# A change to a kernel

A Trainium2 kernel in Tile. Each change is traced through the code before it is run; then its result is given, and at the end why.

## The inputs

From the reference program:

~~~python
D_MODEL = 1024
BATCH = 1
SEQ = 512
DEPTH = 2
N_MIXERS = 2
N_HEADS = 16
HEAD_DIM = D_MODEL // N_HEADS
Q_BLOCK = 128
SSM_GROUP = 16
N_GROUPS = D_MODEL // SSM_GROUP
STATE = 64
D_FF = ((8 * D_MODEL // 3 + 127) // 128) * 128
CONV_W = 3
N_ATTN = (DEPTH + 1) // 2
N_SSM = DEPTH // 2
EPS = 1e-6
DT_MIN = 1e-3
DT_MAX = 1e-1
kernel_name = "hybrid_stickbreak_s5_convffn_adaln"
_drawn_inputs = setup_inputs
def setup_inputs(seed: int = 0) -> dict:
    key = jax.random.key(seed)
    ks = iter(jax.random.split(key, 40))
    nrm = lambda shape, std: jax.random.normal(next(ks), shape, jnp.float32) * std
    D, G, P, H, F = D_MODEL, N_GROUPS, STATE, SSM_GROUP, D_FF
    n_idx = jnp.arange(P, dtype=jnp.float32)
    inp = {}
    inp["x"] = nrm((BATCH, SEQ, D), 1.0)
    inp["c"] = nrm((BATCH, D), 1.0)
    inp["norm_mix"] = 1.0 + nrm((DEPTH, D), 0.02)
    inp["norm_ffn"] = 1.0 + nrm((DEPTH, D), 0.02)
    inp["w_mod"] = nrm((DEPTH, D, 6 * D), 0.5 * D ** -0.5)
    inp["b_mod"] = nrm((DEPTH, 6 * D), 0.02)
    inp["w_qkv"] = nrm((N_ATTN, D, 3 * D), D ** -0.5)
    inp["w_o_attn"] = nrm((N_ATTN, D, D), D ** -0.5)
    inp["w_in_ssm"] = nrm((N_SSM, D, D), D ** -0.5)
    inp["a_re"] = -0.5 + nrm((N_SSM, G, P), 0.01)
    inp["a_im"] = math.pi * n_idx + nrm((N_SSM, G, P), 0.01)
    inp["log_dt"] = jax.random.uniform(next(ks), (N_SSM, G), jnp.float32,
                                       math.log(DT_MIN), math.log(DT_MAX))
    inp["b_re"] = nrm((N_SSM, G, P, H), (2 * H) ** -0.5)
    inp["b_im"] = nrm((N_SSM, G, P, H), (2 * H) ** -0.5)
    inp["c_re"] = nrm((N_SSM, G, H, P), (2 * P) ** -0.5 * 4.0)
    inp["c_im"] = nrm((N_SSM, G, H, P), (2 * P) ** -0.5 * 4.0)
    inp["d_skip"] = nrm((N_SSM, D), 1.0)
    inp["w_glu"] = nrm((N_SSM, D, D), D ** -0.5)
    inp["b_glu"] = nrm((N_SSM, D), 0.02)
    inp["w_o_ssm"] = nrm((N_SSM, D, D), D ** -0.5)
    inp["w_up"] = nrm((DEPTH, D, 2 * F), D ** -0.5)
    inp["conv_w"] = nrm((DEPTH, CONV_W, 2 * F), CONV_W ** -0.5)
    inp["conv_b"] = nrm((DEPTH, 2 * F), 0.02)
    inp["w_down"] = nrm((DEPTH, F, D), F ** -0.5)
    inp["norm_out"] = 1.0 + nrm((D,), 0.02)
    inp["w_fin"] = nrm((D, 2 * D), 0.5 * D ** -0.5)
    inp["b_fin"] = nrm((2 * D,), 0.02)
    return inp
def setup_inputs(seed=0):
    import zlib
    import numpy as np
    out = dict(_drawn_inputs(seed))
    spreads = {}
    factors = {'norm_mix': 8.0,
     'norm_ffn': 7.087,
     'a_re': 64.0,
     'b_im': 2.688,
     'c_im': 2.677,
     'b_glu': 64.0,
     'conv_b': 7.45,
     'norm_out': 8.333,
     'b_re': 2.978,
     'c_re': 2.949,
     'b_fin': 2.902}
    for name, (base, spread) in spreads.items():
        noise = np.random.default_rng([zlib.crc32(name.encode()), seed]).standard_normal(out[name].shape)
        drawn = base * np.exp(spread * noise) if base else spread * noise
        out[name] = __import__('jax').numpy.asarray(drawn.astype(out[name].dtype))
    for name, factor in factors.items():
        out[name] = (out[name] * factor).astype(out[name].dtype)
    return out
~~~

## The kernel

This version passes the check below. Parts that the changes do not touch are left out, as marked.

~~~python
import math
from contextlib import ExitStack, contextmanager
import concourse.bass as bass
import concourse.tile as tile
from concourse import mybir
F32 = mybir.dt.float32
F32R = mybir.dt.float32r
BF16 = mybir.dt.bfloat16
I32 = mybir.dt.int32
AF = mybir.ActivationFunctionType
ALU = mybir.AluOpType
PSUM = bass.MemoryType.PSUM
DRAM = bass.MemoryType.DRAM
P = 128
T = 512
D = 1024
KD = D // P
F = 2816
NF = F // P
NH = 16
HD = 64
NG = 64
NPAIR = NG // 2
GROUPS = (8, 8, 6)
CH = 8
NC = T // CH
EPS = 1e-6
NW = 5
MIDK = 1
STATK = 0
HEADK = 6
HEADS = (1, 2)
HEADB = (3, 2)
HEADW = (4, 8, 11, 13)
UPRE = 12
NACC = 6
NIDLE = (5, 2, 2, 8, 4)
USTG = (6, 7)
BGU = 2
PACE = 6.0
NHOLD = 2
APIN = 7
FILL = (7, 8, 13, 16)
FILL0 = (8, 10, 12, 14)
FILL7 = (6, 9, 12, 15)
TST = (0, 2, 3)
FINK = 5
FINV = 1
FINA = 8
FINS = 8
FINT = 1
FINL = 1
FORD = (0, 1, 2, 3, 4, 5, 6, 7)
FINC = 512
NGLU = 5
NU = 4
NPRE = 3
KPRE = 5
NWT = 4
MIDN = 2
TAIL = 3
QK = 'kq'
BGA = 3
ZM = ((1, 0), (1, 1), (3, 0), (3, 1))
OMB = 9
TAUX = 7
_COLS = [("c0", KD), ("norm_mix", 2 * KD), ("norm_ffn", 2 * KD), ("b_mod", 96), ("norm_out", KD),
         ("b_fin", 16), ("b_glu", KD), ("conv_w", 2 * 3 * 2 * NF), ("conv_b", 2 * 2 * NF),
         ("d_skip", KD), ("log_dt", NPAIR), ("a_re", NPAIR), ("a_im", NPAIR)]
_OFF = {}
# ... lines 71 to 74 left out
NSMALL = _n
NMOD = _OFF["conv_w"]
OUT_SHAPE = (2, D * T // 2)
def trunk(tc, I, out, tap=lambda *a: None):
    with ExitStack() as ctx:
        _trunk(ctx, tc, I, out, tap)
def _trunk(ctx, tc, I, out, tap):
    nc = tc.nc
    V, S, G, PE, SP = nc.vector, nc.scalar, nc.gpsimd, nc.tensor, nc.sync
    def pool(name, bufs=1, **kw):
        return ctx.enter_context(tc.tile_pool(name=name, bufs=bufs, **kw))
# ... lines 86 to 93 left out
    def bank(p=None, name="ps"):
        p = p or mm
        return p.tile([P, 512], F32, tag="b", name=name)
    x = [xp.tile([P, T], F32, tag=f"x{k}", name=f"x{k}") for k in range(KD)]
    small = cp.tile([P, NSMALL], F32, tag="small", name="small")
    consts = cp.tile([P, 272], F32, tag="consts", name="consts")
    gctx = ExitStack()
    gvp = gctx.enter_context(tc.tile_pool(name="gemv", bufs=1, side="right"))
    cact = gvp.tile([P, D], F32, tag="cact", name="cact")
    crow = wp.tile([P, D], F32, tag="wraw", bufs=3, name="crow")[0:1, :]
    SP.dma_start(crow, I["c"])
    crows = wp.tile([P, D], F32, tag="wraw", bufs=3, name="crows")
# ... lines 106 to 110 left out
    ones = cp.tile([P, P], F32, tag="ones", name="ones")
    V.memset(ones, 1.0)
    V.memset(crows, 0.0)
    epst = cp.tile([P, 1], F32, tag="epst", name="epst")
    V.memset(epst, EPS)
    maskb = cp.tile([P, T], BF16, tag="maskb", name="maskb")
    def sm(name, i=0, n=KD):
        o = _OFF[name] + i
        return small[:, o:o + n]
    pin = {"head": []}
    line = {}
    def follow(eng, fn):
        with tc.issue_after(line[eng].ins) if eng in line else ExitStack():
            line[eng] = fn()
        return line[eng]
    def load_w(src, n=D, name="w", own=None, lined=False):
        raw = wp.tile([P, D], F32, tag="wraw", bufs=3, name=name + "_r")
# ... lines 128 to 135 left out
        if own:
            wh, wl = (own.tile([P, D], F32R, tag=name + g, name=name + g) for g in ("_h", "_l"))
        else:
            wh = wp.tile([P, D], F32R, tag="wH", bufs=NW, name=name + "_h")
            wl = wp.tile([P, D], F32R, tag="wL", bufs=NW, name=name + "_l")
# ... lines 141 to 145 left out
    def mm3(ps, lhs, rhs, start, stop, pinned=False):
        (ah, al), (bh, bl) = lhs, rhs
        ins = PE.matmul(ps, ah, bh, start=start, stop=False)
        if pinned:
            tc.keep_in_program_order(ins)
        PE.matmul(ps, ah, bl, start=False, stop=False)
        PE.matmul(ps, al, bh, start=False, stop=stop)
    def head_w(srcs, nm):
        hx = ExitStack()
        own = hx.enter_context(tc.tile_pool(name=f"hw{nm}", bufs=1, side="right", reuse_waits="tile"))
        return hx, [load_w(src, name=f"{nm}{q}", own=own if q < 2 else None) for q, src in enumerate(srcs)]
    def wk(w, k):
        if isinstance(w[0], list):
            return tuple(half[k // 4][:, k % 4 * P:(k % 4 + 1) * P] for half in w)
        return w[0][:, k * P:(k + 1) * P], w[1][:, k * P:(k + 1) * P]
    raw = cp.tile([P, 112], F32, tag="modraw", name="modraw")
    mod = cp.tile([P, 112], F32, tag="mod", name="mod")
    G.memset(raw, 0.0)
    def gemv_step(col, pinned=True, w=None, load=True, lined=False, queue=SP):
        if w is None:
            w = gvp.tile([P, D], F32, tag="wg", bufs=2, name=f"wg{col}")
        if load:
            queue.dma_start(w, I["w_modT"][col * P:(col + 1) * P, :])
        mul = lambda: V.scalar_tensor_tensor(w, w, 1.0, cact, ALU.mult, ALU.mult, accum_out=raw[:, col:col + 1])
        ins = follow("V", mul) if lined else mul()
        if pinned and not lined:
            tc.keep_in_program_order(ins)
    def gemv_fin(col, n=KD):
        b = sm("b_mod", col, n) if col < 96 else sm("b_fin", col - 96, n)
        V.tensor_tensor(mod[:, col:col + n], raw[:, col:col + n], b, ALU.add)
    def mcol(l, v, j):
        return l * 48 + v * 8 + j
# ... lines 178 to 182 left out
    def bg(n, pinned=True, lined=False, queue=SP):
        while n > 0 and bgq:
            c, f = bgq.pop(0)
            if c is None:
                gemv_fin(f)
            else:
                gemv_step(c, pinned, lined=lined, queue=queue)
                n -= 1
        if bgq and bgq[0][0] is None:
            gemv_fin(bgq.pop(0)[1])
    def scale_of(name, l, base):
        a = cp.tile([P, KD], F32, tag=f"A{name}{l}", name=f"A{name}{l}")
        V.scalar_tensor_tensor(a, mod[:, base:base + KD], 1.0, sm(name, l * KD), ALU.add, ALU.mult)
        return a
    HALF = (slice(0, T // 2), slice(T // 2, T))
    FULL = slice(0, T)
    def new_acc():
        return np_.tile([P, T], F32, tag="acc", bufs=1, name="acc")
    def acc_sq(acc, k, cr=FULL):
        if k == 0:
            S.activation(acc[:, cr], x[0][:, cr], AF.Square)
        else:
            sq = np_.tile([P, T], F32, tag="sq", bufs=2, name="sq")
            S.activation(sq[:, cr], x[k][:, cr], AF.Square)
            V.tensor_tensor(acc[:, cr], acc[:, cr], sq[:, cr], ALU.add)
    def rstd_new(acc):
        return dict(acc=acc, ps=bank(aux, "stat"), dg=np_.tile([P, T], F32, tag="dg", bufs=1, name="dg"), bc={})
    def pe_pin(ins):
        tc.keep_in_program_order(ins)
    def sqrt_table():
        warm = np_.tile([P, 64], F32, tag="warm", bufs=1, name="warm")[:, 0:1]
        tc.keep_in_program_order(S.activation(warm, ones[:, 0:1], AF.Sqrt))
    def rstd_y(R, cr, pinned=False, more=(), between=lambda: None):
# ... lines 216 to 225 left out
        v, sd, y, t = (np_.tile([P, 4], F32, tag=g, bufs=2, name=g)[:, :t1 - t0] for g in ("nv", "nsd", "ny", "ntm"))
# ... lines 227 to 233 left out
    def rstd_stat(R, cr, pinned=False):
        t0, t1 = cr.start // P, cr.stop // P
        dg = R["dg"]
        y = rstd_y(R, cr, pinned)
        for i in range(t0, t1):
            ins = V.tensor_scalar(dg[:, i * P:(i + 1) * P], ident, y[:, i - t0:i - t0 + 1], None, ALU.mult)
        return ins
    def rstd_bc(R, cr, pl, pinned=False):
        bc = bank(pl, "rbc")
        ins = PE.matmul(bc[:, cr], ones, R["dg"][:, cr], start=True, stop=True)
        if pinned:
            pe_pin(ins)
        R["bc"][cr.start] = bc
    def new_h():
        hh = [hp_.tile([P, T], F32R, tag=f"hH{k}", name=f"hH{k}") for k in range(KD)]
        hl = [hp_.tile([P, T], F32R, tag=f"hL{k}", name=f"hL{k}") for k in range(KD)]
        return hh, hl
    def half_cols(ap, cr):
        return ap.rearrange("p (j c) -> p j c", j=CH)[:, :, cr.start // CH:cr.stop // CH]
    def norm_tile(h, k, bc, a, b, cr=FULL, pinned=False, first=None, mid=None):
        n = cr.stop - cr.start
        t = np_.tile([P, T], F32, tag="nt1", bufs=2, name="nt1")[:, :n]
        u = np_.tile([P, T], F32, tag="nt2", bufs=1, name="nt2")[:, :n]
# ... lines 257 to 289 left out
    def behind_head(pins=None):
        with ExitStack() as st:
            for ins in pin["head"][-1] if pins is None else pins:
                st.enter_context(tc.issue_after(ins.ins))
            yield
    def resid(mt, ps, gate, cr, acc2, perm, lined=False):
        xs, pv = x[mt][:, cr], ps[:, cr]
        if perm:
            xs = xs.rearrange("p (c j) -> p j c", j=CH)
            pv = half_cols(ps, cr)
        add = lambda: V.scalar_tensor_tensor(xs, pv, gate, xs, ALU.mult, ALU.add)
        follow("V", add) if lined else add()
        if acc2 is not None:
            acc_sq(acc2, mt, cr)
    def out_proj(wsrc, rhs, gcol, acc2, nm, tail=TAIL, perm=False, n=D, after=lambda: None, part=(), last=None, head=None, getw=None, step=lambda: None, early={}):
        nk = len(rhs)
        whole = KD - (tail if acc2 is not None else 0)
        lined = getw is not None
        getw = getw or (lambda mt: early[mt] if mt in early else load_w(wsrc(mt), n=n, name=f"{nm}{mt}"))
        def cols(ap, cr):
            return half_cols(ap, cr) if perm and cr != FULL else ap[:, cr]
        def run(ps, w, cr, mid={}, k0=0, pinned=False):
            for k in range(k0, nk):
                if k in mid:
                    mid[k]()
                mm3(cols(ps, cr), wk(w, k), (cols(rhs[k][0], cr), cols(rhs[k][1], cr)), k == 0, k == nk - 1, k in mid or pinned)
        def gate(mt):
            return mod[:, gcol + mt:gcol + mt + 1]
        part = list(part)
        if not part:
            for mt in range(NHOLD):
                w, ps = getw(mt), bank(name=f"{nm}{mt}")
                for k in range(nk - 1):
                    mm3(ps, wk(w, k), rhs[k], k == 0, False, True)
                part.append((w, ps, nk - 1))
        for mt in range(whole):
            if mt < len(part):
                w, ps, k0 = part[mt]
            else:
                w, ps, k0 = getw(mt), bank(name=f"{nm}{mt}"), 0
            run(ps, w, FULL, k0=k0, pinned=mt < len(part))
            step()
            resid(mt, ps, gate(mt), FULL, acc2, perm, lined)
            after()
        ws = [(mt, getw(mt), bank(name=f"{nm}{mt}")) for mt in range(whole, KD)]
        if acc2 is None:
            return None
# ... lines 337 to 339 left out
        R = rstd_new(acc2)
# ... lines 341 to 357 left out
    def up_src(l, i, s):
        r = (l * 2 * NF + 2 * i + s) * P
        return I["w_up"][r:r + P, :]
    def ffn(l, R, prep=None, last=None, hook=lambda: None):
# ... lines 362 to 365 left out
        with ExitStack() as fc:
            fp = fc.enter_context(tc.tile_pool(name=f"ffn{l}", bufs=1, reuse_waits="tile"))
# ... lines 368 to 374 left out
            def split_next(lined=True):
                if todo:
                    src, n, nm = todo.pop(0)
                    made.append(load_w(src, n=n, name=nm, lined=lined))
            def take():
                if not made:
                    split_next(False)
                return made.pop(0)
            def conv(i, s, ps):
                mt = s * NF + i
                ca = fp.tile([P, T], F32, tag=f"ca{s}", bufs=2, name=f"ca{s}")
                cw = _OFF["conv_w"] + l * 3 * 2 * NF + mt
                cb = _OFF["conv_b"] + l * 2 * NF + mt
                tapw = [small[:, cw + q * 2 * NF:cw + q * 2 * NF + 1] for q in range(3)]
                follow("S", lambda: S.activation(ca, ps, AF.Identity, bias=small[:, cb:cb + 1], scale=tapw[2]))
                for q in (1, 2):
                    follow("V", lambda: V.scalar_tensor_tensor(ca[:, q:], ps[:, :T - q], tapw[2 - q], ca[:, q:], ALU.mult, ALU.add))
                return ca
            def unit_out(i, j, pss, nxt=lambda: None):
                cg = conv(i, 0, pss[0])
                nxt()
                m = bank(aux if i < 2 else mm, "gm") if prep else fp.tile([P, T], F32, tag="gm", bufs=1, name="gm")
# ... lines 397 to 401 left out
                gh = fp.tile([P, T], F32R, tag=f"gH{j}", name=f"gH{i}")
                gl = fp.tile([P, T], F32R, tag=f"gL{j}", name=f"gL{i}")
# ... lines 404 to 409 left out
            def pace(us):
                credit[0] += us
                while credit[0] >= PACE:
                    credit[0] -= PACE
                    step()
# ... lines 415 to 444 left out
                def after():
                    if l == 0 and gi < 2:
                        bg(1, lined=True)
                    pace(5.4)
# ... lines 449 to 460 left out
    def attention(acc):
        with ExitStack() as av_, ExitStack() as ac:
            vp = av_.enter_context(tc.tile_pool(name="attnv", bufs=1, reuse_waits="tile"))
            otile = lambda i, nm: vp.tile([P, T], F32, tag=f"o{i}", name=nm)
            wgs = vp.tile([P, 4, D], F32, tag="vn", name="wgs")
            def wload(v, k):
                c = mcol(0, v, k)
                pe_pin(SP.dma_start(wgs[:, (2 * k + 1 - v) % 4, :], I["w_modT"][c * P:(c + 1) * P, :]))
# ... lines 469 to 472 left out
            a = cp.tile([P, KD], F32, tag="Amix0", name="Amix0")
            def loads(k):
                for v in (1, 0):
                    wload(v, k)
                raw = wp.tile([P, D], F32, tag="wraw", bufs=3, name=f"wv{k}_r")
                pin["load"] = SP.dma_start(raw, I["w_v"][k * P:(k + 1) * P, :])
                pe_pin(pin["load"])
                return raw
            def high(k):
                w = [wp.tile([P, D], F32R, tag=f"w{g.upper()}", bufs=NW, name=f"wv{k}_{g}") for g in "hl"]
                pe_pin(S.activation(w[0], raws[k], AF.Copy))
                return w
            def gv_mul(v, k):
                gemv_step(mcol(0, v, k), True, wgs[:, (2 * k + 1 - v) % 4, :], False)
            def gv(v, k):
                gv_mul(v, k)
                gv_act(v, k)
            def gv_act(v, k):
                c = mcol(0, v, k)
                pe_pin(S.activation(mod[:, c:c + 1], raw[:, c:c + 1], AF.Identity, bias=sm("b_mod", c, 1)))
                if v:
                    gain(k)
            def gain(k):
                wn = sm("norm_mix", k, 1)
                pe_pin(S.activation(a[:, k:k + 1], mod[:, mcol(0, 1, k):mcol(0, 1, k) + 1], AF.Identity, bias=wn, scale=wn))
            def prods(k, w):
                for i in vo:
                    nb, tt = divmod(i, 4)
                    mm3(vb[i], (h[0][k][:, tt * P:(tt + 1) * P], h[1][k][:, tt * P:(tt + 1) * P]),
                        (w[0][:, nb * 512:(nb + 1) * 512], w[1][:, nb * 512:(nb + 1) * 512]), k == 0, k == KD - 1, k == 0)
            R = rstd_new(acc)
            R["bc"] = {0: bank(aux, "rbc"), T // 2: bank(name="rbc")}
            rb = np_.tile([P, T], F32, tag="sq", bufs=2, name="rb")
            raw0 = wp.tile([P, D], F32, tag="wraw", bufs=3, name="wv0_r")
# ... lines 507 to 509 left out
            wv0 = [wp.tile([P, D], F32R, tag=f"w{g.upper()}", bufs=NW, name=f"wv0_{g}") for g in "hl"]
# ... lines 511 to 516 left out
            def dg(cr):
                for i in range(cr.start // P, cr.stop // P):
                    dst = R["dg"][:, i * P:(i + 1) * P]
                    if cr.start:
                        G.tensor_scalar(dst, ident, y[:, i:i + 1], 0.0, ALU.mult, ALU.add)
                    else:
                        pe_pin(S.activation(dst, ident, AF.Copy, scale=y[:, i:i + 1]))
            def rbc(cr):
                pe_pin(PE.matmul(R["bc"][cr.start][:, cr], ones, R["dg"][:, cr], start=True, stop=True))
            def high0(q):
                cs = slice(q * 512, (q + 1) * 512)
                pe_pin(S.activation(wv0[0][:, cs], raw0[:, cs], AF.Copy))
            def low0(q):
                cs = slice(q * 512, (q + 1) * 512)
                pe_pin(V.tensor_tensor(wv0[1][:, cs], raw0[:, cs], wv0[0][:, cs].bitcast(F32), ALU.subtract))
            h = new_h()
            nt = np_.tile([P, T], F32, tag="nt1", bufs=2, name="nt1_0")
            af = np_.tile([P, T], F32, tag="nt2", bufs=1, name="nt2_0")
            def norm0(cr):
                pe_pin(V.tensor_tensor(nt[:, cr], x[0][:, cr], R["bc"][cr.start][:, cr], ALU.mult))
            def affine0(cr):
                for dst in (h[0][0], af):
                    pe_pin(S.activation(dst[:, cr], nt[:, cr], AF.Identity, bias=mod[:, 0:1], scale=a[:, 0:1]))
            def rest0(cr):
                pe_pin(V.tensor_tensor(h[1][0][:, cr], af[:, cr], h[0][0][:, cr].bitcast(F32), ALU.subtract))
# ... lines 542 to 546 left out
            def prod0(tiles, terms):
                for i in tiles:
                    nb, tt = divmod(i, 4)
                    for p_, q in terms:
                        pe_pin(PE.matmul(vb[i], h[p_][0][:, tt * P:(tt + 1) * P], wv0[q][:, nb * 512:(nb + 1) * 512], start=p_ == 0 and q == 0, stop=False))
            HI, LO = ((0, 0), (0, 1)), ((1, 0),)
# ... lines 553 to 581 left out
                def mid():
                    nxt[0] = high(k + 1) if k < KD - 1 else None
                    pe_pin(V.tensor_tensor(w[1], raws[k], w[0].bitcast(F32), ALU.subtract))
                    if k < KD - 1:
                        gv(1, k + 1)
# ... lines 587 to 596 left out
            vn = vp.tile([P, 4, D], F32, tag="vn", name="vn")
# ... lines 598 to 605 left out
            warm = np_.tile([P, 64], F32, tag="warm", bufs=1, name="warm")[:, 0:1]
            pe_pin(S.activation(warm, ones[:, 0:1], AF.Sigmoid))
            ap = ac.enter_context(tc.tile_pool(name="attn", bufs=1, reuse_waits="tile"))
            kz = [[ap.tile([P, T], F32R, tag=f"kz{b}{h2}", name=f"kz{b}{h2}") for h2 in range(2)] for b in range(2)]
# ... lines 610 to 621 left out
            def v_diff(i, order):
                nb, tt = divmod(i, 4)
                dst = vn[:, tt, nb * 512:(nb + 1) * 512]
                order("V", lambda: V.tensor_tensor(dst, dst, vs[i], ALU.subtract))
# ... lines 626 to 630 left out
            qkw = {}
            def qk_load(pr, nm, lined=False):
                s = "qk".index(nm)
                qkw[pr, nm] = load_w(I["w_qk"][(2 * pr + s) * P:(2 * pr + s + 1) * P, :], name=f"w{nm}{pr}", lined=lined)
            def proj(pr, todo=None):
                units, r = [], [None, None]
                qk[pr] = r
                order = free if todo is None else follow
                def unit(s, w, ps, k):
                    mm3(ps, wk(w, k), (h[0][k], h[1][k]), k == 0, k == KD - 1, pr > 0)
                    if k == KD - 1:
                        if todo is None:
                            evict(s, ps)
                        else:
                            todo.append(lambda: evict(s, ps))
                def evict(s, ps):
                    lo, hi = slice(0, HD), slice(HD, P)
                    if s:
                        kl = kz[pr % 2]
                        st = [ap.tile([P, T], F32R, tag=g, bufs=2, name=f"{g}{pr}") for g in ("kA", "kB")]
                    else:
                        st = [np_.tile([P, T], F32, tag=g, bufs=2, name=f"q_{g}{pr}").bitcast(F32R) for g in ("sq", "nt1")]
# ... lines 653 to 659 left out
                    r[s] = st + kl if s else st
                for nm in QK:
                    s, w, ps = "qk".index(nm), qkw[pr, nm], bank(name=f"{nm}{pr}")
                    units += [lambda s=s, w=w, ps=ps, k=k: unit(s, w, ps, k) for k in range(KD)]
                return units
            def z_row(pr, i, order=free):
# ... lines 666 to 668 left out
                n = (i + 1) * P
                m = max(n, 2 * P)
                zs = []
                for h2 in range(2):
                    z = bank(mm if (i, h2) in ZM else aux, f"z{pr}_{i}_{h2}")
                    q = qs[h2][:, i * P:(i + 1) * P]
                    pe_pin(PE.matmul(z[:, :m], q, ks[h2][:, :m], start=True, stop=False))
                    pe_pin(PE.matmul(z[:, :m], q, ks[2 + h2][:, :m], start=False, stop=True))
                    zs.append(z)
                for h2 in range(2):
                    om = ap.tile([P, T], F32, tag="om", bufs=OMB, name="om")
                    order("S", lambda: S.activation(om[:, :n], zs[h2][:, :n], AF.Sigmoid, scale=-scale))
                    pin["scan"] = order("V", lambda: V.tensor_tensor_scan(om[:, :n][:, ::-1], om[:, :n][:, ::-1], maskb[:, T - n:][:, ::-1], 1.0, ALU.mult, ALU.max))
                    wts[pr][h2][i] = om
            wT = {}
            def t_grp(pr, gi, order=free):
                js = ((0,), (1,), (2, 3))[gi]
                for h2 in range(2):
                    pt = bank(aux if pr >= TAUX else mm, name=f"t{pr}_{h2}_{gi}")
                    c = 0
                    for j in js:
                        for i in range(j, 4):
                            pe_pin(PE.transpose(pt[:, c:c + P], wts[pr][h2][i][:, j * P:(j + 1) * P], ident))
                            c += P
                    t = ap.tile([P, T], F32, tag="wT", bufs=NWT, name="wT")
                    order("S", lambda: S.activation(t[:, :c], pt[:, :c], AF.Identity, bias=ones[:, 0:1], scale=-1.0))
                    wT[pr, h2, gi] = t
            po = {}
            def av(pr, js, order=free):
                if 0 in js:
                    po[pr] = bank(name=f"o{pr}")
                for j in js:
                    for h2 in range(2):
                        src = wT[pr, h2, min(j, 2)]
                        src = src[:, 256:384] if j == 3 else src[:, :T - j * P]
                        hd = (2 * pr + h2) * HD
                        pe_pin(PE.matmul(po[pr][h2 * HD:(h2 + 1) * HD, j * P:], vn[:, j, hd:hd + HD], src, start=j == 0, stop=j == 3))
                if 3 in js and pr >= 6:
                    S.activation(oh[pr], po[pr], AF.Copy)
                    V.tensor_tensor(ol[pr], po[pr], oh[pr].bitcast(F32), ALU.subtract)
                elif 3 in js:
                    o = otile(pr, f"oT{pr}")
                    order("S", lambda: S.activation(o, po[pr], AF.Copy))
                    tap(f"o{pr}", o)
                    oT[pr] = o
            def window(pr, units, fill=FILL, hooks={}):
                n, done = len(units), 0
                pv = pr - 1
                for st, share in enumerate(fill):
                    want = -(-n * share // 16)
                    for u in units[done:want]:
                        u()
                    done = max(done, want)
                    if pv >= 0:
                        if st == TST[0]:
                            t_grp(pv, 0)
                            t_grp(pv, 1)
                        if st == TST[1]:
                            av(pv, (0, 1))
                            t_grp(pv, 2)
                        if st == TST[2]:
                            av(pv, (2, 3))
                    if pr < 8 and st < 4:
                        z_row(pr, st)
                    if st in hooks:
                        hooks[st]()
                for u in units[done:]:
                    u()
            def wsrc(mt):
                return I["w_oa"][mt * P:(mt + 1) * P, :]
            def middle(pr, gemvs, split, own=lambda k: None):
                todo, pv = [], pr - 1
                units = proj(pr + 1, todo)
                work = lambda q: bg(gemvs[q], lined=True, queue=G)
                def run(a, b):
                    for u in units[a:b]:
                        u()
                run(0, 7)
                work(0)
                split[0]()
                work(1)
                t_grp(pv, 0, follow)
                t_grp(pv, 1, follow)
                z_row(pr, 0, follow)
                run(7, 8)
                z_row(pr, 1, follow)
                work(2)
                todo[0]()
                split[1]()
                run(8, 13)
                own(0)
                av(pv, (0, 1), follow)
                t_grp(pv, 2, follow)
                z_row(pr, 2, follow)
                own(1)
                run(13, 16)
                todo[1]()
                av(pv, (2, 3), follow)
                z_row(pr, 3, follow)
                for k in range(2, KPRE):
                    own(k)
            for pr in range(2):
                for nm in QK:
                    qk_load(pr, nm)
                if pr == 0:
                    todo = []
                    for u in proj(0, todo):
                        u()
                    for i in range(2):
                        v_diff(i, free)
                    for evict in todo:
                        evict()
                    for i in range(2, 8):
                        v_diff(i, follow)
            part = []
            window(0, proj(1), FILL0)
            with behind_head([last_load]):
                bg(BGA, queue=G)
            for nm in QK:
                qk_load(2, nm)
            for pr in range(1, 6):
                middle(pr, (2, 1, 1) if pr > 1 else (0, 1, 1), [lambda nm=nm: qk_load(pr + 2, nm, True) for nm in QK])
            oh, ol = [None] * KD, [None] * KD
            def o_tiles(k):
                oh[k], ol[k] = (hp_.tile([P, T], F32R, tag=f"h{g}{k}", name=f"o{g}{k}") for g in "HL")
            def o_split(k, order=follow):
                o_tiles(k)
                order("S", lambda: S.activation(oh[k], oT[k], AF.Copy))
                order("V", lambda: V.tensor_tensor(ol[k], oT[k], oh[k].bitcast(F32), ALU.subtract))
            def out_w(mt):
                part.append([load_w(wsrc(mt), name=f"wo{mt}", lined=True), None])
            def out_w2():
                out_w(1)
                out_w(2)
            middle(6, (2, 1, 1), [lambda: out_w(0), out_w2], o_split)
            for k in (6, 7):
                o_tiles(k)
            def wo_unit(mt, k):
                if not k:
                    part[mt][1] = bank(name=f"wo{mt}")
                if oh[k] is None:
                    o_split(k)
                mm3(part[mt][1], wk(part[mt][0], k), (oh[k], ol[k]), k == 0, False, APIN < 8)
            def wo_units(ks, mts):
                return [lambda mt=mt, k=k: wo_unit(mt, k) for k in ks for mt in mts]
            window(7, wo_units(range(KPRE), range(3)), FILL7)
            with behind_head([pin["scan"]]):
                bg(4, False)
            early = {mt: load_w(wsrc(mt), name=f"wo{mt}", lined=True) for mt in (3, 4)}
            def half_w(mt, tags):
                early[mt] = load_w(wsrc(mt), name=f"wo{mt}", own=[otile(q, f"wo{mt}_{i}").bitcast(F32R) for i, q in enumerate(tags)])
            window(8, wo_units(range(KPRE, 7), range(3)), hooks={0: lambda: half_w(5, (6, 7, 0, 1)), 2: lambda: half_w(6, (2, 3, 4, 5))})
            ac.close()
            acc2 = new_acc()
            R = out_proj(wsrc, list(zip(oh, ol)), mcol(0, 2, 0), acc2, "wo", part=[(w, ps, 7) for w, ps in part], early=early,
                         head=([up_src(0, q, s) for q in range(2) for s in range(2)], "upo"))
        return R
    sB = dram.tile([8, P, 2, 512], F32, tag="sB", name="sB")
    sC = dram.tile([8, P, 8, P], F32, tag="sC", name="sC")
    sT = dram.tile([8, P, 8, P], F32, tag="sT", name="sT")
    sR = dram.tile([8, P, 2, 256], F32, tag="sR", name="sR")
    sL = dram.tile([2, 8, NPAIR * P], F32, tag="sL", name="sL")
    decay = cp.tile([P, NPAIR], F32, tag="decay", name="decay")
    def ssm_prep(fc):
        pp = fc.enter_context(tc.tile_pool(name="prep", bufs=1, reuse_waits="tile"))
        E = G
        def cmul(orr, oi, ar, ai, br, bi, t1, t2, e=E):
            e.tensor_tensor(t1, ar, br, ALU.mult)
            e.tensor_tensor(t2, ai, bi, ALU.mult)
            e.tensor_tensor(orr, t1, t2, ALU.subtract)
            e.tensor_tensor(t1, ar, bi, ALU.mult)
            e.tensor_tensor(t2, ai, br, ALU.mult)
            e.tensor_tensor(oi, t1, t2, ALU.add)
        def bcast(ap, n):
            return ap.rearrange("p (q o) -> p q o", o=1).to_broadcast([P, ap.shape[1], n])
        def gen():
            pw = pp.tile([P, 2, 9, NPAIR], F32, tag="pw", name="pw")
            npi = pp.tile([P, 9, NPAIR], F32, tag="npi", name="npi")
            fr, fi = (pp.tile([P, NPAIR], F32, tag=g, name=g) for g in ("fr", "fi"))
            tc1 = ExitStack()
            pt_ = tc1.enter_context(tc.tile_pool(name="prept", bufs=1, reuse_waits="tile"))
            def v32(tag, n=NPAIR, dt=F32):
                return pt_.tile([P, n], dt, tag=tag, name=tag)
            def expo(dst, src):
                xx, k, r, p = (v32(f"e{q}") for q in range(4))
                ki = v32("eki", dt=I32)
                MAGIC = 12582912.0
                V.tensor_scalar(xx, src, -87.0, 88.0, ALU.max, ALU.min)
                V.tensor_scalar(k, xx, 1.4426950408889634, MAGIC, ALU.mult, ALU.add)
                V.tensor_scalar(k, k, MAGIC, None, ALU.subtract)
                V.scalar_tensor_tensor(r, k, -0.693145751953125, xx, ALU.mult, ALU.add)
                V.scalar_tensor_tensor(r, k, -1.4286068203094173e-06, r, ALU.mult, ALU.add)
                cs = [1 / 5040, 1 / 720, 1 / 120, 1 / 24, 1 / 6, 0.5, 1.0]
                V.tensor_scalar(p, r, cs[0], None, ALU.mult)
                for c in cs[1:]:
                    V.scalar_tensor_tensor(p, p, c, r, ALU.add, ALU.mult)
                V.tensor_scalar(k, k, 8388608.0, 127.0 * 8388608.0, ALU.mult, ALU.add)
                V.tensor_copy(ki, k)
                V.scalar_tensor_tensor(dst, p, 1.0, ki.bitcast(F32), ALU.add, ALU.mult)
            are, aim = sm("a_re", 0, NPAIR), sm("a_im", 0, NPAIR)
            dt, mag, ph = v32("dt"), v32("mag"), v32("ph")
            expo(dt, sm("log_dt", 0, NPAIR))
            V.tensor_tensor(ph, are, dt, ALU.mult)
            expo(mag, ph)
            yield
            yield
            V.tensor_tensor(ph, aim, dt, ALU.mult)
            NA = 9
            an, k, co, si = (pt_.tile([P, NA, NPAIR], F32, tag=g, name=g) for g in ("an", "sk", "co", "si"))
            for q in range(NA):
                V.tensor_scalar(an[:, q, :], ph, float(1 << q), None, ALU.mult)
            MAGIC = 12582912.0
            V.tensor_scalar(k, an, 0.15915494309189535, MAGIC, ALU.mult, ALU.add)
            V.tensor_scalar(k, k, MAGIC, None, ALU.subtract)
            for c in (-6.28125, -0.0019350051879882812, -3.019916050561233e-07):
                V.scalar_tensor_tensor(an, k, c, an, ALU.mult, ALU.add)
            V.tensor_scalar(an, an, 3.1415925, -3.1415925, ALU.min, ALU.max)
            S.activation(si, an, AF.Sin)
            V.scalar_tensor_tensor(an, an, -1.0, an, ALU.mult, ALU.max)
            V.tensor_scalar(an, an, -1.0, math.pi / 2, ALU.mult, ALU.add)
            S.activation(co, an, AF.Sin)
            V.memset(pw[:, 0, 0, :], 1.0)
            V.memset(pw[:, 1, 0, :], 0.0)
            for q in range(4):
                for ri, u in enumerate((co, si)):
                    V.tensor_tensor(pw[:, ri, 1 << q, :], mag, u[:, q, :], ALU.mult)
                if q < 3:
                    V.tensor_tensor(mag, mag, mag, ALU.mult)
            V.tensor_copy(decay, mag)
            tmp, tmp2 = (pt_.tile([P, 3, NPAIR], F32, tag=g, name=g) for g in ("c1", "c2"))
            for n, base in ((1, 2), (3, 4)):
                m0, m1 = (pw[:, ri, base:base + 1, :].to_broadcast([P, n, NPAIR]) for ri in range(2))
                cmul(pw[:, 0, base + 1:base + 1 + n, :], pw[:, 1, base + 1:base + 1 + n, :], pw[:, 0, 1:1 + n, :], pw[:, 1, 1:1 + n, :], m0, m1, tmp[:, :n, :], tmp2[:, :n, :])
            E.tensor_scalar(npi, pw[:, 1], -1.0, 0.0, ALU.mult, ALU.add)
            den, lr, t1, t2 = v32("den"), v32("lr"), v32("ft1"), v32("ft2")
            V.tensor_scalar(lr, pw[:, 0, 1, :], 1.0, None, ALU.subtract)
            li = pw[:, 1, 1, :]
            V.tensor_tensor(t1, are, are, ALU.mult)
            V.tensor_tensor(t2, aim, aim, ALU.mult)
            V.tensor_tensor(den, t1, t2, ALU.add)
            V.reciprocal(den, den)
            V.tensor_tensor(t1, lr, are, ALU.mult)
            V.tensor_tensor(t2, li, aim, ALU.mult)
            V.tensor_tensor(fr, t1, t2, ALU.add)
            V.tensor_tensor(fr, fr, den, ALU.mult)
            V.tensor_tensor(t1, li, are, ALU.mult)
            V.tensor_tensor(t2, lr, aim, ALU.mult)
            V.tensor_tensor(fi, t1, t2, ALU.subtract)
            V.tensor_tensor(fi, fi, den, ALU.mult)
            yield
            yield
            lf = pt_.tile([P, 2, 8, NPAIR], F32, tag="lf", name="lf")
            lt1, lt2 = (pt_.tile([P, 8, NPAIR], F32, tag=g, name=g) for g in ("lt1", "lt2"))
            f0, f1 = (f.rearrange("p (o q) -> p o q", o=1).to_broadcast([P, 8, NPAIR]) for f in (fr, fi))
            cmul(lf[:, 0, ::-1, :], lf[:, 1, ::-1, :], pw[:, 0, :8, :], pw[:, 1, :8, :], f0, f1, lt1, lt2)
            yield
            yield
            def lf_out():
                pt = bank(aux, "ptl")
                for m in range(4):
                    pe_pin(PE.transpose(pt[:, m * P:(m + 1) * P], lf[:, m // 2, m % 2 * 4:m % 2 * 4 + 4, :].rearrange("p a q -> p (a q)"), ident))
                lt = pt_.tile([P, 4, P], F32, tag="lt", name="lt")
                S.activation(lt.rearrange("p m n -> p (m n)"), pt, AF.Copy)
                SP.dma_start(sL.rearrange("r (s a) (q n) -> (a q) (r s) n", s=2, n=P), lt)
            HP = NPAIR // 2
            for hb in range(2):
                ps_ = slice(hb * HP, (hb + 1) * HP)
                tb = pt_.tile([P, 2, HP, NC], F32, tag="tb", name="tb")
                tt = pt_.tile([P, 2, HP, 32], F32, tag="tt", name="tt")
# ... lines 938 to 952 left out
            pb = tc2.enter_context(tc.tile_pool(name="prepb", bufs=1, reuse_waits="tile"))
            kza = pb.tile([P, 2, 112 + P], F32, tag="kz", name="kz")
            bda = pb.tile([P, 2, 2, 4, 32], F32, tag="bd", name="bd")
            E.memset(kza[:, :, :112], 0.0)
            E.memset(bda, 0.0)
            t1 = pb.tile([P, 4 * 144], F32, tag="t1", name="t1")
            t2 = pb.tile([P, 4 * 144], F32, tag="t2", name="t2")
            bb = pb.tile([P, 2, NPAIR, 16], F32, tag="bb", name="bb")
            ball = pb.tile([P, 2, NPAIR, 16], F32, tag="bl", name="ball")
            for ri in range(2):
                G.dma_start(ball[:, ri].rearrange("p a b -> p (a b)"), I[("b_re", "b_im")[ri]])
            def v3(t):
                return t[:, :512].rearrange("p (q o) -> p q o", o=16)
# ... lines 966 to 969 left out
            def direct(bi, bd, cl):
                pk = bank(aux, f"pk{bi}")
                for ri in range(2):
                    for q in range(4):
                        pe_pin(PE.matmul(pk[q * 32:(q + 1) * 32, :P], bd[:, ri, q, :], cl[:, ri, q, 0:8, :].rearrange("p a h -> p (a h)"), start=ri == 0, stop=ri == 1))
                kz = kza[:, bi % 2, :]
                S.activation(kz[:, 112:], pk[:, :P], AF.Copy)
                V.scalar_tensor_tensor(kz[:, 112:128], delta, sm("d_skip", bi, 1), kz[:, 112:128], ALU.mult, ALU.add)
            def t_out(bi, js):
                kz = kza[:, bi % 2, :]
                for j in js:
                    held(sT[bi].rearrange("(h j) g c -> j g h c", j=8)[j], kz[:, 112 - 16 * j:240 - 16 * j])
            def held(out, in_):
                tc.keep_in_program_order(SP.dma_start(out, in_))
            def load_bl(bi):
                put = held if bi else G.dma_start
                lam = pb.tile([P, 2, 512], F32, tag="lam", name="lam")
                bt = pb.tile([P, 2, 512], F32, tag="bt", name="bt")
                cs = slice(bi * 512, (bi + 1) * 512)
                for ri in range(2):
                    put(lam[:, ri, :], sL[ri, :, cs].rearrange("(o j) x -> o j x", o=1).to_broadcast([16, 8, 512]))
                    put(bt[:, ri, :], I[("b_reT", "b_imT")[ri]][:, cs].rearrange("h (o x) -> h o x", o=1).to_broadcast([16, 8, 512]))
                return lam, bt
            def cl_out(bi, cl):
                for ri in range(2):
                    for g2 in range(2):
                        held(sC[bi, ri * 64:ri * 64 + 64].rearrange("n (q g) c -> g n q c", g=2)[g2],
                             cl[g2 * 64:g2 * 64 + 64, ri, :, 1:, :].rearrange("n q a h -> n q (a h)"))
            owe = None
            nxt = load_bl(0)
            for bi in range(8):
                qs = slice(bi * 4, bi * 4 + 4)
                bl = pb.tile([P, 2, 512], F32, tag="bl", name="bl")
# ... lines 1003 to 1008 left out
                bc = pb.tile([P, 2, 4, 16], F32, tag="bc", name="bc")
# ... lines 1010 to 1012 left out
                cl = pb.tile([P, 2, 4, 9, 16], F32, tag="cl", name="cl")
                def v4(t):
                    return t[:, :4 * 144].rearrange("p (q a h) -> p q a h", q=4, a=9)
                def cpv(ap):
                    v = ap[:, :, qs].rearrange("p a q -> p q a")
                    return v.rearrange("p q (a o) -> p q a o", o=1).to_broadcast([P, 4, 9, 16])
                def cv(ri):
                    return bc[:, ri].rearrange("p q (o h) -> p q o h", o=1).to_broadcast([P, 4, 9, 16])
# ... lines 1021 to 1045 left out
        def step():
            try:
                with behind_head(), behind_head(pin["prep"]):
                    next(g)
                return True
            except StopIteration:
                return False
        return step
    sU = dram.tile([8, CH, P, NC], F32, tag="sU", name="sU")
    sV = dram.tile([T + 1, D], F32, tag="sV", name="sV")
    def ssm(R):
# ... lines 1057 to 1059 left out
        with ExitStack() as zc:
            zp = zc.enter_context(tc.tile_pool(name="ssz", bufs=1, reuse_waits="tile"))
            zf = [zp.tile([P, T], F32, tag=f"z{k}", name=f"z{k}") for k in range(KD)]
            blk = [dict() for _ in range(8)]
            with ExitStack() as sc:
                tp = sc.enter_context(tc.tile_pool(name="sst", bufs=1, reuse_waits="tile"))
                def load_scan(bi):
                    d = blk[bi]
                    d["B"] = tp.tile([P, 2, 512], F32, tag="pB", bufs=2, name="pB")
                    d["R"] = tp.tile([P, 2, 256], F32, tag="pR", bufs=2, name="pR")
                    for g, src in (("B", sB), ("R", sR)):
                        follow("P", lambda: SP.dma_start(d[g].rearrange("p r n -> p (r n)"), src[bi].rearrange("p r n -> p (r n)")))
                def load_out(bi):
                    d = blk[bi]
                    d["T"] = tp.tile([P, 8, P], F32, tag="pT", bufs=2, name="pT")
                    d["C"] = tp.tile([P, 8, P], F32, tag="pC", bufs=2, name="pC")
                    for g, src in (("T", sT), ("C", sC)):
                        follow("P", lambda: SP.dma_start(d[g].rearrange("p r n -> p (r n)"), src[bi].rearrange("p r n -> p (r n)")))
# ... lines 1078 to 1085 left out
                sp = sc.enter_context(tc.tile_pool(name="ssm", bufs=1, reuse_waits="tile"))
                dense = []
                def run(n):
                    for q in range(min(n, len(dense))):
                        dense.pop(0)()
                def mm(*q, **kw):
                    pe_pin(PE.matmul(*q, **kw))
                def u_out(bi, ps):
                    d = blk[bi]
                    ut = sp.tile([P, CH, NC], F32, tag="ut", bufs=2, name="ut")
                    S.activation(ut, ps.rearrange("p (c j) -> p j c", j=CH), AF.Copy)
                    S.dma_start(sU[bi].rearrange("j p c -> p j c"), ut)
                    u = d["u"] = sp.tile([P, 8, NC], F32, tag="u", bufs=NU, name="u")
                    pin["u"] = SP.dma_start(u.rearrange("p g c -> p (g c)"), sU[bi].rearrange("j (h g) c -> h j (g c)", g=8))
# ... lines 1100 to 1103 left out
                rhos = [sp.tile([P, 4, NC], F32, tag=f"rho{q}", name=f"rho{q}") for q in range(2)]
                sts = [sp.tile([P, 8, NC], F32, tag=f"st{q}", name=f"st{q}") for q in range(2)]
# ... lines 1106 to 1108 left out
                def st_scan(bi):
# ... lines 1110 to 1119 left out
                    R = d["R"]
# ... lines 1121 to 1123 left out
                    def tmp(tag, bufs=1):
                        return sp.tile([P, 2, 256], F32, tag=tag, bufs=bufs, name=tag)
# ... lines 1126 to 1141 left out
                def st_out(bi):
                    d = blk[bi]
                    u, st = d["u"], d["st"]
                    py = bank(aux, name=f"py{bi}")
                    for src, tab in ((u, "T"), (st, "C")):
                        for q in range(4):
                            for g2 in range(2):
                                mm(py[g2 * 64:g2 * 64 + 64, q * P:(q + 1) * P], src[:, 2 * q + g2, :], d[tab][:, 2 * q + g2, :],
                                   start=tab == "T" and q == 0, stop=tab == "C" and q == 3)
                    yn = d["yn"] = sp.tile([P, 8, 4, 16], F32, tag="yn", bufs=2, name="yn")
                    S.activation(yn.rearrange("p i q h -> p q i h"), py.rearrange("p (q i h) -> p q i h", q=4, i=8), AF.Copy)
                def st_tr(bi):
                    yn = blk[bi]["yn"]
                    for i in range(4):
                        pe_pin(PE.transpose(pz[:, i * P:(i + 1) * P], yn[:, 2 * i:2 * i + 2].rearrange("p i q h -> p (i q h)"), ident))
                    for i in range(2):
                        for g2 in range(2):
                            S.activation(zf[bi][g2 * 64:g2 * 64 + 64].rearrange("p (a i c) -> p a i c", a=4, i=2)[:, :, i, :],
                                         pz[i * 64:i * 64 + 64].rearrange("p (a g c) -> p a g c", a=4, g=2)[:, :, g2, :], AF.Gelu_apprx_tanh)
                    tap(f"z{bi}", zf[bi])
                def u_units(bi):
                    with behind_head(pin["head"][HEADW[bi - 4]]):
                        w = load_w(I["w_in"][bi * P:(bi + 1) * P, :], name=f"win{bi}")
                    ps = bank(name=f"u{bi}")
                    def unit(k):
                        mm3(ps, wk(w, k), (h[0][k], h[1][k]), k == 0, k == KD - 1, True)
                        if k == KD - 1:
                            u_out(bi, ps)
                    dense.extend(lambda k=k: unit(k) for k in range(KD))
                def glu_units(k):
                    with behind_head([u_loads]):
                        w = load_w(I["w_gluk"][k * P:(k + 1) * P, :], n=NGLU * P, name=f"wglk{k}")
                    S.activation(zh[0][k], zf[k], AF.Copy)
                    V.tensor_tensor(zh[1][k], zf[k], zh[0][k].bitcast(F32), ALU.subtract)
                    dense.extend(lambda mt=mt: mm3(gb[mt], wk(w, mt), (zh[0][k], zh[1][k]), k == 0, k == KD - 1, True) for mt in range(NGLU))
                def glu_w(mt):
                    return load_w(I["w_glu"][(mt - NGLU) * P:(mt - NGLU + 1) * P, :], name=f"wgl{mt}")
# ... lines 1179 to 1216 left out
            gp = zc.enter_context(tc.tile_pool(name="ssg", bufs=1, reuse_waits="tile"))
            gz = []
            for mt in range(KD):
# ... lines 1220 to 1226 left out
                sg = gp.tile([P, T], F32, tag="sg", bufs=2, name="sgl")
                S.activation(sg, ps, AF.Sigmoid, bias=sm("b_glu", mt, 1))
                V.tensor_tensor(sg, sg, zf[mt], ALU.mult)
                gh = gp.tile([P, T], F32R, tag=f"gzH{mt}", name=f"gzH{mt}")
                gl = gp.tile([P, T], F32R, tag=f"gzL{mt}", name=f"gzL{mt}")
# ... lines 1232 to 1237 left out
            R = out_proj(lambda mt: I["w_os"][mt * P:(mt + 1) * P, :], gz, mcol(1, 2, 0), acc2, "wos", perm=True, after=lambda: bg(min(1, sum(q[0] is not None for q in bgq) - 24)),
# ... lines 1239 to 1241 left out
    warm0 = np_.tile([P, 64], F32, tag="warm", bufs=1, name="warm")[:, 0:1]
# ... lines 1243 to 1246 left out
    def idle(n, rhs=None):
        for q in range(n):
            pe_pin(PE.matmul(spare[:, :P], ones, ones if rhs is None else rhs[:, :P], start=True, stop=True))
# ... lines 1250 to 1256 left out
    for k in range(KD):
        sq = acc if k == 0 else np_.tile([P, T], F32, tag=("sq", "nt1")[k % 2], bufs=2, name="sq")
# ... lines 1259 to 1263 left out
    R = attention(acc)
    for k in range(KD):
        tap(f"x1_{k}", x[k])
    R = ffn(0, R, prep=ssm_prep)
    for k in range(KD):
        tap(f"x2_{k}", x[k])
    R = ssm(R)
# ... lines 1271 to 1273 left out
    H = T // 2
    out_t = out[0].rearrange("(d t) -> d t", t=H)
    out_n = out[1].rearrange("(t d) -> t d", d=D)
    with ExitStack() as fctx:
        F_ = {}
        def hook():
            bg(1000)
            gctx.close()
            op = F_["op"] = fctx.enter_context(tc.tile_pool(name="fin", bufs=1, side="right", reuse_waits="tile"))
            F_["a"] = scale_of("norm_out", 0, mcol(2, 1, 0))
            sF = dram.tile([D], F32, tag="sF", name="sF")
            SP.dma_start(sF.rearrange("(k p) -> p k", p=P), b)
            F_["brow"] = op.tile([P, D], F32, tag="brow", name="brow")
            SP.dma_start(F_["brow"], sF.rearrange("(o d) -> o d", o=1).to_broadcast([P, D]))
        ca, cb = HALF
        def last(R):
            op, a, brow = F_["op"], F_["a"], F_["brow"]
            bcs = op.tile([P, H], F32, tag="bcs", name="bcs")
            bci = S.activation(bcs, R["bc"][0][:, ca], AF.Copy)
            sq = op.tile([P, T], F32, tag="sq", name="sq7")
            sqi = V.tensor_tensor(sq[:, cb], x[KD - 1][:, cb], x[KD - 1][:, cb], ALU.mult)
            xa = [op.tile([P, H], F32, tag=f"xa{k}", name=f"xa{k}") for k in range(KD)]
# ... lines 1296 to 1299 left out
            def tr(ks):
                for k in ks:
                    for tt in range(2):
                        pe_pin(PE.transpose(pt[2 * tt + k // 4][:, (k % 4) * P:(k % 4 + 1) * P], xa[k][:, tt * P:(tt + 1) * P], ident))
            y = rstd_y(R, cb, True, [sq], lambda: tr(range(FINK)))
            tr(range(FINK, KD))
            o2 = [op.tile([P, 2, H], F32, tag=f"o2{q}", name="fo") for q in range(4)]
            for q, k in enumerate(FORD):
                t = op.tile([P, H], F32, tag="t", bufs=4, name="ft")
# ... lines 1309 to 1320 left out
            for q in [(1, n - 1)] + [(tt, c) for tt in range(2) for c in range(n) if (tt, c) != (1, n - 1)]:
# ... lines 1322 to 1324 left out
                o = op.tile([P, FINC], F32, tag="on", bufs=2 * n, name="fn")
# ... lines 1326 to 1334 left out
    def pack(w):
        k, m = w.shape
        return w.reshape(k // P, P, m // P, P).transpose(2, 1, 0, 3).reshape(m, k)
    def vec(v):
        return v.reshape(-1, P).T
    def pairs(v):
        return v.reshape(NPAIR, 2 * 64).T
    def pairs16(v):
        return v.reshape(NPAIR, P, 16).transpose(1, 0, 2).reshape(P, NPAIR * 16)
# ... lines 1344 to 1392 left out
def _assemble(o):
    import numpy as np
    return np.concatenate([o[0].reshape(D, T // 2).T, o[1].reshape(T // 2, D)], axis=0).reshape(1, T, D)
def kernel(**inputs):
    import concourse.bacc as bacc
    from concourse.bass_utils import run_bass_kernel_spmd
    arrays = {f"in_{k}_dram": v for k, v in _layout(inputs).items()}
    nc = bacc.Bacc("TRN2", target_bir_lowering=False, num_devices=1)
    aps = {k: nc.dram_tensor(f"in_{k}_dram", arrays[f"in_{k}_dram"].shape, F32, kind="ExternalInput").ap()
           for k in (n[3:-5] for n in arrays)}
    out = nc.dram_tensor("out_0_dram", OUT_SHAPE, F32, kind="ExternalOutput").ap()
    with tile.TileContext(nc, schedule_with_timeline_sim=True) as tc:
        trunk(tc, aps, out)
    r = run_bass_kernel_spmd(nc, [arrays], core_ids=[0])
    return _assemble(r.results[0]["out_0_dram"])
~~~

## The check

Each version is built for the chip and then run in the instruction-level simulator with its race detector on. The run must end, and the outputs must be finite and agree with the reference within bounds. A version can fail by a data race, a semaphore race, a deadlock, NaN or inf, wrong values, a read of memory that it has not written, or a refusal by the build. The simulator fills memory that was never written with NaN and refuses most reads of bytes that still belong to an earlier tile. Tile gives a tile its slot at its first write; tiles of one tag take their slots in the order in which the code first writes them, while other ready work may be reordered; a deadlock over slots is found when the kernel is built.

## Change 1, to the kernel above

~~~diff
--- before.py
+++ after.py
@@ -787,7 +787,7 @@
             for nm in QK:
                 qk_load(2, nm)
             for pr in range(1, 6):
-                middle(pr, (2, 1, 1) if pr > 1 else (0, 1, 1), [lambda nm=nm: qk_load(pr + 2, nm, True) for nm in QK])
+                middle(pr, ((0, 1, 1), (3, 1, 1), (3, 1, 1), (2, 1, 1), (2, 1, 1))[pr - 1], [lambda nm=nm: qk_load(pr + 2, nm, True) for nm in QK])
             oh, ol = [None] * KD, [None] * KD
             def o_tiles(k):
                 oh[k], ol[k] = (hp_.tile([P, T], F32R, tag=f"h{g}{k}", name=f"o{g}{k}") for g in "HL")
@@ -800,7 +800,7 @@
             def out_w2():
                 out_w(1)
                 out_w(2)
-            middle(6, (2, 1, 1), [lambda: out_w(0), out_w2], o_split)
+            middle(6, (0, 1, 1), [lambda: out_w(0), out_w2], o_split)
             for k in (6, 7):
                 o_tiles(k)
             def wo_unit(mt, k):
~~~

### Trace

1. Hunk 1 replaces the `gemvs` tuple passed to `middle(pr, ...)` for pr 1..5. Before: (0,1,1), then (2,1,1) four times. After: (0,1,1), (3,1,1), (3,1,1), (2,1,1), (2,1,1). Hunk 2 changes `middle(6, ...)` from (2,1,1) to (0,1,1). Touched: the counts given to `bg`, hence the `wg` tag (bufs=2, pool `gemv`), columns of `raw` and `mod`, the queue `bgq`, and the GpSimd DMA queue. No shape, PSUM bank or explicit semaphore changes.

2. Count by hand. Before: pr 1 gives 2, pr 2..5 give 4 each, so 16, pr 6 gives 4; total 22. After: 2 + 5 + 5 + 4 + 4 + 2 = 22. The cumulative count after each pr was 2, 6, 10, 14, 18, 22; it becomes 2, 7, 12, 16, 20, 22. At the end of `middle(6)` the two versions have popped the same number of gemv steps, so `bg(4, False)` after window 7 begins at the same queue place.

3. Is the tuple index in range? `[pr - 1]` with pr = 1..5 gives 0..4, and the outer tuple has five entries. For pr = 1 the entry is (0,1,1), as before; pr = 3 gives (3,1,1), pr = 5 gives (2,1,1). Each has three elements, and `work` uses `gemvs[0..2]`. The index is in range.

4. Does `bg(0)` behave? For `middle(6)`, `work(0)` calls `bg(0, lined=True, queue=G)`. The `while n > 0` loop is skipped; then `if bgq and bgq[0][0] is None` may pop one fin. After any earlier nonzero `bg`, a fin left at the head was already popped by that call's last line, unless two fins are adjacent; popping a fin then merely follows its predecessors in list order. `middle(1)` already uses a zero count, and the function body shows it is harmless.

5. Can a fin read `raw` columns too early? `gemv_fin(f)` reads `raw[:, col:col+n]`; entries leave `bgq` in list order by `pop(0)`, so every gemv step queued before the fin has been traced before it. Tile tracks the RAW on `raw`. The order of entries is unchanged; only the call sites move. No stale read follows.

6. Is any `mod` column used sooner than it is produced? In attention, `mod` columns for v 0 and 1 come from `gv_act`, outside this queue. `out_proj` uses `mcol(0, 2, 0)`, read after `middle(6)`, and by then the total is the same 22 plus 4. No consumer of queue results appears between `middle(1)` and `middle(6)`: `proj`, `z_row`, `t_grp` and `av` use `h`, `kz`, `wts`, `wT`, `vn`. Timing of production only becomes earlier or equal at each boundary (7≥6, 12≥10, 16≥14, 20≥18, 22=22).

7. Does a run of three steps deadlock over `wg`? Each `gemv_step` allocates `wg` with bufs=2, loads by `G.dma_start`, then multiplies under `follow("V", ...)`. Step 3 needs the slot of step 1, which frees when step 1's multiply ends. That multiply precedes step 3's load in code and is chained on V behind earlier `line["V"]` instructions: the previous gemv multiply or an earlier scan. It needs its own DMA, `cact`, the zeroed `raw` and the V chain, all earlier in code.

8. Could the V chain wait on something behind the third load? In `middle(2)`, after `run(0, 7)` comes `work(0)`; the preceding `line["V"]` entry is from `middle(1)`: its `todo[1]()` eviction or the `z_row(1, 3)` scan. These depend on PE products and ScalarE sigmoids traced earlier. The G queue carries these loads without `keep_in_program_order` on the DMA; a blocked third load could hold later G work, but the wait is on an earlier V instruction, so no cycle closes. Two-in-flight already met a third in `work(1)`: 2+1 steps in succession with only `split[0]()` between.

9. Does `split[0]()` suffer? It is `qk_load(pr+2, ..., True)`, using `wraw` (bufs=3) and `wH`/`wL` (NW=5). Its lined instructions are traced after three multiplies rather than two, a delay only; the body of `load_w` is partly left out. Its slot order within `wraw` is the same, since `wg` lies in another tag and pool. In `middle(6)`, `out_w(0)` follows the fin-only `work(0)`, with fewer V instructions ahead of it.

10. WAR on `wg`: the load of a new tile over an old one waits on the release of all accessors, which Tile produces. The multiply writes `w` in place, also tracked. `accum_out` targets a distinct `raw` column for each step; `G.memset(raw, 0.0)` was traced before all. The DMA semaphores are Tile's; no hand increment exists here.

11. Values: each step computes the same product from the same `I["w_modT"]` row block, merely at another time. Space is unchanged, as no tile is added.

12. Weighing: riskiest is the third consecutive `wg` load at pr 2 and 3, closed by the first step's multiply standing earlier in code on the V line. Everything else is redistribution of an equal total. The forecast is that the version passes.

Verdict before the run: it passes the check (chance of passing: 93 in 100).

### Result

The version passed the check. It also gave the right result on a Trainium2 chip.

## Why change 1 passed

A near version read memory that it had not written, or went out of bounds:

~~~text
RuntimeError: Attempt to read data for sbuf tensor mod_110 (id: 23) accessed memory that's uninitialized
~~~

From that version to this one:

~~~diff
--- before.py
+++ after.py
@@ -788,5 +788,5 @@
                 qk_load(2, nm)
             for pr in range(1, 6):
-                middle(pr, (2, 1, 1) if pr > 1 else (0, 1, 1), [lambda nm=nm: qk_load(pr + 2, nm, True) for nm in QK])
+                middle(pr, ((0, 1, 1), (3, 1, 1), (3, 1, 1), (2, 1, 1), (2, 1, 1))[pr - 1], [lambda nm=nm: qk_load(pr + 2, nm, True) for nm in QK])
             oh, ol = [None] * KD, [None] * KD
             def o_tiles(k):
~~~

The rule comes from the code: `bg(n)` pops n products in list order and writes `mod` only when it pops the `gemv_fin` behind them, so a `mod` column that this queue fills exists only once enough steps have been drawn. The edit could most easily have broken that total. `middle(6, (0, 1, 1), ...)` draws 2 steps where it drew 4. The two entries `(3, 1, 1)` for pr 2 and 3 draw 5 each where they drew 4. The sum over the six middles stays 2+5+5+4+4+2 = 22, and at every boundary before it the running count is no smaller than it was.

The near version already has the `(0, 1, 1)` of `middle(6)` but keeps `(2, 1, 1) if pr > 1 else (0, 1, 1)`. It draws 2+16+2 = 20, two short. Its message names a read of uninitialized `mod_110`, which fits a `gemv_fin` left in the queue when its columns were read. `raw` is zeroed by `G.memset(raw, 0.0)`, `mod` by no printed line. The contents of `bgq` are left out, so which fin and which reader is not pinned; a gate or gain column used after attention is likely.

The trace in hindsight. Step 2 decided it: 22 before and 22 after, with running counts 2, 7, 12, 16, 20, 22 against 2, 6, 10, 14, 18, 22; recounted, all hold. Step 6 turns this into the right condition, that no column is produced later at a boundary. The 3 steps of `bg(BGA, queue=G)` come on top in both versions; step 6's total of "22 plus 4" before `out_proj` leaves them out, which does not change the comparison. Step 9's "fin-only `work(0)`" is a guess about the unprinted `bgq`: the last lines of `bg` normally take the head fin already, as step 4 says. Steps 7 to 9 rest partly on the left-out bodies of `load_w`, `z_row` and `evict`; the pass settles for the checker that three lined `wg` steps in a row with `bufs=2` build and end (unlined, `bg(BGA, queue=G)` with `BGA = 3` already drew three in a row before the change), and the chip run gave the right result.

To carry over. When background work drawn from a queue by count is moved between call sites, sum the counts up to each reader of its results: here two draws taken from one call were added in earlier ones; without them a column is read before the step that writes it is issued.
